# A change to a kernel

A Trainium2 kernel in Tile for eight cores. Each change is traced through the code before it is run; then its result is given, and at the end why.

## The inputs

From the reference program:

~~~python
D_MODEL = 1024
BATCH = 1
SEQ = 512
DEPTH = 1
HEAD_DIM = 64
DSA_GROUPS = ((128, 1), (512, 4), (2048, 16))
DSA_HEADS_PER_GROUP = 4
DSA_HEADS = DSA_HEADS_PER_GROUP * len(DSA_GROUPS)
MOBA_HEADS = 8
MOBA_BLOCK = 256
MOBA_TOPK = 3
MOBA_Q_CHUNK = 64
D_FF = ((8 * D_MODEL // 3 + 127) // 128) * 128
DSA_WIDTH = DSA_HEADS * HEAD_DIM
MOBA_WIDTH = MOBA_HEADS * HEAD_DIM
DSA_OUT = DSA_HEADS_PER_GROUP * HEAD_DIM
IN_WIDTH = 3 * DSA_WIDTH + 3 * MOBA_WIDTH + 2 * D_MODEL
EPS = 1e-6
NEG = -1e30
kernel_name = "hybrid_dilated_moba_macaron"
f32 = jnp.float32
_drawn_inputs = setup_float32
def setup_float32(seed: int = 0) -> dict:
    key = jax.random.key(0)
    ks = jax.random.split(key, 16)
    def dense(k, fan_in, fan_out):
        return jax.random.normal(k, (DEPTH, fan_in, fan_out), f32) * fan_in ** -0.5
    def gain(k):
        return 1.0 + 0.02 * jax.random.normal(k, (DEPTH, D_MODEL), f32)
    return {
        "x": jax.random.normal(ks[0], (BATCH, SEQ, D_MODEL), f32),
        "norm_ffn1": gain(ks[1]),
        "ffn1_gate": dense(ks[2], D_MODEL, D_FF),
        "ffn1_up": dense(ks[3], D_MODEL, D_FF),
        "ffn1_down": dense(ks[4], D_FF, D_MODEL),
        "norm_mix": gain(ks[5]),
        "w_in": dense(ks[6], D_MODEL, IN_WIDTH),
        "w_up_a": dense(ks[7], DSA_OUT, D_MODEL),
        "w_up_b": dense(ks[8], MOBA_WIDTH, D_MODEL),
        "w_out": dense(ks[9], D_MODEL, D_MODEL),
        "norm_ffn2": gain(ks[10]),
        "ffn2_gate": dense(ks[11], D_MODEL, D_FF),
        "ffn2_up": dense(ks[12], D_MODEL, D_FF),
        "ffn2_down": dense(ks[13], D_FF, D_MODEL),
        "norm_final": 1.0 + 0.02 * jax.random.normal(ks[14], (D_MODEL,), f32),
    }
def setup_float32(seed=0):
    import zlib
    import numpy as np
    out = dict(_drawn_inputs(seed))
    spreads = {}
    factors = {'norm_ffn1': 5.979, 'norm_mix': 7.312, 'norm_ffn2': 7.537, 'norm_final': 2.878}
    for name, (base, spread) in spreads.items():
        noise = np.random.default_rng([zlib.crc32(name.encode()), seed]).standard_normal(out[name].shape)
        drawn = base * np.exp(spread * noise) if base else spread * noise
        out[name] = __import__('jax').numpy.asarray(drawn.astype(out[name].dtype))
    for name, factor in factors.items():
        out[name] = (out[name] * factor).astype(out[name].dtype)
    return out
def setup_inputs():
    return {k: jnp.asarray(v).astype(jnp.bfloat16) for k, v in setup_float32(0).items()}
~~~

## The kernel

This version passes the check below. Lines that stand in the diff are not repeated here, as marked.

~~~python
import contextlib
import numpy as np
from concourse import mybir
import concourse.bass as bass
W8 = ("core_a", "core_b", "hbm")
bf = mybir.dt.bfloat16
f16 = mybir.dt.float16
f32 = mybir.dt.float32
AF = mybir.ActivationFunctionType
OP = mybir.AluOpType
AX = mybir.AxisListType
P = 128
FN = (118, 117, 117)
EPS = 1e-6
GROUPS = [list(range(8))]
# ... lines 16 to 23 stand in the diff
def _tables():
    import ml_dtypes
    NEG = -1e30
    row = np.arange(128)
    r, a = row // 32, row % 32
    mask = np.zeros((4, 128, 512), np.float32)
    for T in range(4):
        qpos = 128 * T + 4 * a + r
        kpos = 128 * (T - 1) + np.arange(256)
        d = qpos[:, None] - kpos[None, :]
        mask[T, :, :256] = np.where((d >= 0) & (d <= 128) & (kpos >= 0)[None, :], 0, NEG)
        b = np.arange(128)
        d4 = (32 * T + a)[:, None] - b[None, :]
        mask[T, :, 256:384] = np.where(d4 >= 0, 0, NEG)
# ... lines 38 to 44 stand in the diff
    qa = np.zeros((8, 4, 3, 256), np.float32)
    ka = np.zeros((8, 4, 3, 640), np.float32)
    am = np.zeros((8, 1, 1024), np.float32)
    for c in range(8):
        j, h = c // 2, c % 2
        am[c, 0, :512] = 2.0 ** -(c + 1)
        am[c, 0, 512:] = pos
        for g in range(3):
            s = np.float32(2.0) ** np.float32(-8.0 * (4 * g + j + 1) / 12)
            hi = np.float32(np.float16(s))
            lo = np.float32(s - hi)
            q = rq[2 * h:2 * h + 2].reshape(256)
            qa[c, 0, g], qa[c, 1, g] = hi, lo
            qa[c, 2, g] = qa[c, 3, g] = -q
            kp = pos if g == 0 else rk
            o = 128 if g == 0 else 0
            ka[c, 0, g, o:o + 512] = ka[c, 1, g, o:o + 512] = kp
            ka[c, 2, g, o:o + 512], ka[c, 3, g, o:o + 512] = hi, lo
    h16 = np.float16
    return (mask.astype(ml_dtypes.bfloat16), cb, qa.reshape(8, 4, 768).astype(h16),
            ka.reshape(8, 4, 1920).astype(h16), am.astype(h16))
def kernel(tc, ins, outs):
    nc = tc.nc
    mask_d, cb_d, qa_d, ka_d, am_d = [nc.inline_tensor(t, name=f"ct{i}") for i, t in enumerate(_tables())]
    out = outs[0][0]
    x_d = ins["x"][0]
    V, S, G, T_, SP = nc.vector, nc.scalar, nc.gpsimd, nc.tensor, nc.sync
    ET = mybir.EngineType
    pid = SP.partition_id()
    pj = pid // 2
    pe_pid = T_.partition_id()
    pe_h = pe_pid % 2
    dv_h = V.partition_id() % 2
    dep = mybir.DependencyInfo(mybir.DependencyClass.Sync, mybir.DependencyReason.DATA)
    with contextlib.ExitStack() as st:
        sb = st.enter_context(tc.sbuf_pool(name="sb", bufs=1))
        pp = st.enter_context(tc.psum_pool(name="pp", bufs=8))
        def ps():
            return pp.tile([P, 512], f32, name="ps", tag="ps")
        def t(shape, dt, name):
# ... lines 85 to 106 stand in the diff
            d = SP.dma_start(out=out_, in_=in_)
            if key is not None:
# ... lines 109 to 117 stand in the diff
        G.memset(onesb[:], 1.0)
        nhalf = t([P, 4], f32, "nhalf")
# ... lines 120 to 161 stand in the diff
            G.tensor_tensor(out_ap, m[:, 0:n], nhalf[:, 0:n], OP.pow)
        def rsq_newton(out_ap, ss_ap, n):
            i32 = mybir.dt.int32
            m, y, u = tmp("rsm", 8), tmp("rsy", 8), tmp("rsu", 8)
            a, y0, u = m[:, 0:n], y[:, 0:n], u[:, 0:n]
            V.tensor_scalar(a, ss_ap, 1.0 / 1024, EPS, OP.mult, OP.add)
            V.tensor_single_scalar(y0.bitcast(i32), a.bitcast(i32), 1, OP.logical_shift_right)
            V.tensor_scalar(y0.bitcast(i32), y0.bitcast(i32), -1.0, float(0x5F3759DF), OP.mult, OP.add)
            for it in range(3):
                V.tensor_tensor(u, y0, y0, OP.mult)
# ... lines 172 to 226 stand in the diff
                V.tensor_tensor(a[0:n], sg[0:n], z[0:n, 256:512], OP.mult)
            else:
                gn, un = tmp("gn"), tmp("un")
                r = rb[0:n, H * 256:H * 256 + 256]
                V.tensor_tensor(gn[0:n], z[0:n, 0:256], r, OP.mult)
# ... lines 232 to 276 stand in the diff
            cs = slice(H * 256, H * 256 + 256)
# ... lines 278 to 287 stand in the diff
                    T_.matmul(z[:, 0:256], w[:, k, :], X1[:, k, bass.ds(dyn * 256, 256)], start=(k == 0), stop=(k == 7))
                elif H is None:
                    T_.matmul(z[:], w[:, k, :], X1[:, k, :], start=(k == 0), stop=(k == 7))
                else:
                    T_.matmul(z[:, H * 256:H * 256 + 256], w[:, k, :], X1[:, k, H * 256:H * 256 + 256], start=(k == 0), stop=(k == 7))
        def vals(w, z, blocks, strided):
            for b in blocks:
# ... lines 295 to 347 stand in the diff
        V.tensor_tensor(qkM[0:64, 0:512], zA[0:64, :], rb8[0:64, :], OP.mult)
        for b in range(4):
            S.activation(vN[:, b + 1, :], zE[:, b * 128:(b + 1) * 128], AF.Copy, scale=rc1[:, b:b + 1])
        sm, rs, nm = t([P, 6], f32, "sm"), t([P, 6], f32, "rs"), t([P, 6], f32, "nm")
        pr = {}
        def smax(c, z, n):
            V.tensor_reduce(nm[:, c:c + 1], z[:, 0:n], AX.X, OP.max, negate=True)
        def sexp(c, z, n):
            pr[c] = tmp("pr", 512, f16, 6)
            S.activation(pr[c][:, 0:n], z[:, 0:n], AF.Exp, bias=nm[:, c:c + 1], accum_out=sm[:, c:c + 1])
        dgs = {}
        def sdiag(c):
            V.reciprocal(rs[:, c:c + 1], sm[:, c:c + 1])
            dgs[c] = tmp("dgs", 128, f16, 6)
            V.tensor_scalar_mul(dgs[c][:], id16[:], rs[:, c:c + 1])
        def ptr(c, n):
            zt = ps()
            for b in range(n // 128):
                T_.matmul(zt[:, b * 128:(b + 1) * 128], pr[c][:, b * 128:(b + 1) * 128], dgs[c][:], start=True, stop=True)
            return zt
        pM = t([P, 4, 512], f16, "pM")
        zS = {}
        for q in range(4):
            z = zS[q] = ps()
            n = 128 * (q + 1)
            T_.matmul(z[:, 0:n], qkM[0:65, q * 128:(q + 1) * 128], qkM[0:65, 512:512 + n], start=True, stop=False)
            T_.matmul(z[:, n - 128:n], idb, tri, start=False, stop=True)
        res = "p (b r) -> p r b"
        def kres(g, z, o):
            V.tensor_tensor(kD[0:64, g, 0:512].rearrange("p (r b) -> p r b", r=4), z[o:o + 64, :].rearrange(res, r=4),
                            rb1[o:o + 64, :].rearrange(res, r=4), OP.mult)
        for q in range(2):
            smax(q, zS[q], 128 * (q + 1))
            sexp(q, zS[q], 128 * (q + 1))
        V.tensor_tensor(kD[0:64, 0, 128:640], zB[0:64, :], rb1[0:64, :], OP.mult)
        sdiag(0)
        smax(2, zS[2], 384)
        sexp(2, zS[2], 384)
        sdiag(1)
        smax(3, zS[3], 512)
        sexp(3, zS[3], 512)
        zD = ps()
        proj(wD, zD, dyn=pe_h)
        zt0 = ptr(0, 128)
        zt1 = ptr(1, 256)
        S.copy(pM[:, 0:1, 0:128], zt0[:, 0:128].rearrange("p (b f) -> p b f", f=128))
        S.copy(pM[:, 0:2, 128:256], zt1[:, 0:256].rearrange("p (b f) -> p b f", f=128))
        kres(1, zB, 64)
        sdiag(2)
        kres(2, zC, 0)
        sdiag(3)
        rh8 = t([P, 256], f32, "rh8")
        V.tensor_copy(rh8[:], rb8[:, bass.ds(dv_h * 256, 256)])
        prm = "p (t a r) -> p t r a"
        opm = "p (t r a) -> p t r a"
        V.tensor_tensor(qD[0:64, 2, :].rearrange(opm, t=2, r=4), zC[64:128, bass.ds(dv_h * 256, 256)].rearrange(prm, t=2, r=4),
                        rh8[64:128].rearrange(prm, t=2, r=4), OP.mult)
        for g in range(2):
            V.tensor_tensor(qD[0:64, g, :].rearrange(opm, t=2, r=4), zD[g * 64:g * 64 + 64, 0:256].rearrange(prm, t=2, r=4),
                            rh8[g * 64:g * 64 + 64].rearrange(prm, t=2, r=4), OP.mult)
        zF = ps()
        vals(wF, zF, range(4), True)
        zy0 = ps()
        T_.matmul(zy0[0:64, 0:256], vN[:, 1, 0:64], pM[:, 0, 0:256], start=True, stop=False)
        T_.matmul(zy0[0:64, 128:256], vN[:, 2, 0:64], pM[:, 1, 128:256], start=False, stop=True)
        zt2 = ptr(2, 384)
        zt3 = ptr(3, 512)
        ym = [t([64, 256], f16, f"ym{h}") for h in range(2)]
        V.tensor_copy(ym[0][:], zy0[0:64, 0:256])
        bcast(("ym", 0), YM[0][:], ym[0][:])
        S.copy(pM[:, 0:3, 256:384], zt2[:, 0:384].rearrange("p (b f) -> p b f", f=128))
        V.tensor_copy(pM[:, 0:4, 384:512], zt3[:].rearrange("p (b f) -> p b f", f=128))
        for b in range(4):
            S.activation(vR[:, b, :], zF[:, b * 128:(b + 1) * 128], AF.Copy, scale=rc1[:, 4 + b:5 + b])
        for q in range(2):
            z = zS[4 + q] = ps()
            T_.matmul(z[:], idb, mask[:, q, :], start=True, stop=False)
            T_.matmul(z[:, 0:256], qD[0:68, 0, q * 128:(q + 1) * 128], kD[0:68, 0, bass.ds(pe_h * 256 + 128 * q, 256)], start=False, stop=False)
            for g in (1, 2):
                for r in range(4):
                    T_.matmul(z[32 * r:32 * r + 32, 128 + 128 * g:256 + 128 * g], qD[0:68, g, q * 128 + 32 * r:q * 128 + 32 * r + 32],
                              kD[0:68, g, r * 128:(r + 1) * 128], start=False, stop=(g == 2), tile_position=(0, 32 * r))
            smax(4 + q, z, 512)
            sexp(4 + q, z, 512)
            sdiag(4 + q)
        zy1 = ps()
        for b in range(4):
            o = 128 if b == 3 else 0
            T_.matmul(zy1[0:64, o:256], vN[:, 1 + b, 0:64], pM[:, b, 256 + o:512], start=(b == 0), stop=(b == 3))
        V.tensor_copy(ym[1][:], zy1[0:64, 0:256])
        bcast(("ym", 1), YM[1][:], ym[1][:])
        zGa, zGb = ps(), ps()
        proj(wGa, zGa)
        gza, gzb = t([P, 512], f32, "gza"), t([P, 512], f32, "gzb")
        pD = t([P, 2, 512], f16, "pD")
        zt4 = ptr(4, 512)
        S.copy(pD[:, 0, :], zt4[:])
        proj(wGb, zGb)
        zt5 = ptr(5, 512)
        V.tensor_copy(pD[:, 1, :], zt5[:])
        V.tensor_tensor(gza[:], zGa[:], rb1[:], OP.mult)
        V.tensor_tensor(gzb[:], zGb[:], rb1[:], OP.mult)
        vNf = vN[:].rearrange("p b f -> p (b f)")
        zd = ps()
        for q in range(2):
            for b in range(2):
                T_.matmul(zd[0:64, q * 128:(q + 1) * 128], vNf[:, bass.ds(pe_h * 256 + 128 * (q + b) + 64, 64)], pD[:, q, b * 128:(b + 1) * 128],
                          start=(b == 0), stop=False)
            for g in (1, 2):
                for r in range(4):
                    T_.matmul(zd[0:64, q * 128 + 32 * r:q * 128 + 32 * r + 32], vR[:, r, (g - 1) * 64:g * 64],
                              pD[:, q, 128 + 128 * g + 32 * r:128 + 128 * g + 32 * r + 32], start=False, stop=(g == 2 and r == 3))
        yd = t([64, 256], f16, "yd")
        S.copy(yd[:].rearrange(prm, t=2, r=4), zd[0:64, 0:256].rearrange(opm, t=2, r=4))
        bcast("yd", YA[:], yd[:])
# ... lines 463 to 480 stand in the diff
        m1s = []
        zb = ps()
        for H in range(2):
            for c in range(8):
                T_.matmul(zb[:, H * 256:H * 256 + 256], wub[:, c, :], YM[H][:, c, :], start=(c == 0), stop=(c == 7))
        m1 = t([P, 512], f32, "m1")
        V.scalar_tensor_tensor(m1[:], gzb[:], 1.0, zb[:], OP.add, OP.mult)
        za = [ps(), ps()]
        for H in range(2):
            cs = slice(H * 256, H * 256 + 256)
            for j in range(4):
                T_.matmul(za[H][:, 0:256], wua[:, j, :], YA[:, 2 * j + H, :], start=(j == 0), stop=(j == 3))
            m2 = tmp("m2")
            V.scalar_tensor_tensor(m2[:], gza[:, cs], 1.0, za[H][:, 0:256], OP.add, OP.mult)
            mg = tmp("mg", 256, f16)
# ... lines 496 to 502 stand in the diff
            for k in range(8):
                T_.matmul(zo[:, 0:256], wo[:, k, :], MGF[:, H, k, 0:256], start=(k == 0), stop=(k == 7))
            x2g = tmp("x2g", 256, f16)
            V.scalar_tensor_tensor(x2g[:], zo[:, 0:256], hg2[:], x1g2[:, cs], OP.mult, OP.add)
            bcast(("x2", H), X2[:, H], x2g[:])
            V.scalar_tensor_tensor(x2[:, cs], zo[:, 0:256], 0.5, x1[:, cs], OP.mult, OP.add)
            S.activation(sq2[:, cs], x2[:, cs], AF.Square)
            zc = ps()
            for k in range(2):
                T_.matmul(zc[:, k:k + 1], sq2[:, (2 * H + k) * 128:(2 * H + k + 1) * 128], onesb[:], start=True, stop=True)
# ... lines 513 to 519 stand in the diff
            rc2 = tmp("rc2", 2)
            rsq_pow(rc2[:], ss2t[:], 2)
# ... lines 522 to 562 stand in the diff
~~~

## The check

Each version is built for the chip and then run in the instruction-level simulator with its race detector on. The run must end, and the outputs must be finite and agree with the reference within bounds. A version can fail by a data race, a semaphore race, a deadlock, NaN or inf, wrong values, a read of memory that it has not written, or a refusal by the build. The simulator fills memory that was never written with NaN and refuses most reads of bytes that still belong to an earlier tile. Tile gives a tile its slot at its first write; tiles of one tag take their slots in the order in which the code first writes them, while other ready work may be reordered; a deadlock over slots is found when the kernel is built. The race detector takes semaphore waits and drains, with what follows from them, as order. Queue order serves between TensorE's matmuls and transposes, except in the row-tile case below; on another engine it does not order a compute instruction's write after an earlier compute instruction's read, whatever the distance. It also counts as data races, when nothing orders them, two engines on one PSUM bank and 32-partition quadrant, reads included; two matmuls from different row tiles of one tiling mode into one bank and quadrant; and two Pool instructions in which different Q7 cores both read or both write the same 16 partitions, the cores being counted from each operand's start partition. A wait on an engine's compute instruction covers its earlier compute instructions. Most reads of SBUF or PSUM bytes last written under another tensor's name are refused, padding included.

## Change 1, to the kernel above

~~~diff
--- before.py
+++ after.py
@@ -16,8 +16,8 @@
 def input_shard_spec():
     c = (None, None, W8)
     return {
-        "ffn1_gate": c, "ffn1_up": c, "ffn1_down": c,
-        "ffn2_gate": c, "ffn2_up": c, "ffn2_down": c,
+        "ffn1_gate": c, "ffn1_up": c, "ffn1_down": (None, W8, None),
+        "ffn2_gate": c, "ffn2_up": c, "ffn2_down": (None, W8, None),
         "w_up_a": c, "w_up_b": c, "w_out": c,
         "norm_mix": (None, W8), "norm_ffn2": (None, W8),
     }
@@ -38,7 +38,10 @@
         mask[T, :, 384:512] = np.where((d4 >= 0) & (d4 % 4 == 0), 0, NEG)
     mask = mask.reshape(2, 2, 128, 512).transpose(0, 2, 1, 3).reshape(2, 128, 1024)
     tri = np.where(row[:, None] >= row[None, :], 0, NEG).astype(np.float32)
-    cb = np.concatenate([np.eye(128, dtype=np.float32), tri], 1).astype(ml_dtypes.bfloat16)
+    sel = np.zeros((128, 2, 32), np.float32)
+    for q in range(2):
+        sel[row, q, 16 * q + row % 16] = 1
+    cb = np.concatenate([np.eye(128, dtype=np.float32), tri, sel.reshape(128, 64)], 1).astype(ml_dtypes.bfloat16)
     pos = np.arange(512)
     rq = pos.reshape(4, 32, 4).transpose(0, 2, 1).reshape(4, 128)
     rk = pos.reshape(128, 4).T.reshape(512)
@@ -85,22 +88,26 @@
             return sb.tile(shape, dt, name=name)
         def tmp(name, w=256, dt=f32, bufs=3):
             return sb.tile([P, w], dt, name=name, tag=name, bufs=bufs)
-        A = [[t([P, 8, 256], f16, f"A{i}{h}") for i in range(3)] for h in range(2)]
+        RX = [t([P, 8, 256], f16, f"RX{h}") for h in range(2)]
+        RY = [t([P, 2, 1024], f16, f"RY{h}") for h in range(2)]
+        XR = t([P, 8, 64], f16, "XR")
         X1 = t([P, 8, 512], f16, "X1")
         X2 = t([P, 2, 8, 256], f16, "X2")
         h1 = X2
-        MGF = t([P, 2, 8, 260], f16, "MGF")
-        SS1 = t([P, 8, 8], f32, "SS1")
+        MGF = t([P, 2, 8, 256], f16, "MGF")
+        SS1 = [t([P, 8, 2], f32, "SS10"), t([P, 8, 6], f32, "SS11")]
         SS2 = [t([P, 8, 2], f32, f"SS2{h}") for h in range(2)]
         YM = [t([64, 8, 256], f16, f"YM{h}") for h in range(2)]
         YA = t([64, 8, 256], f16, "YA")
-        shared = A[0] + A[1] + [X1, X2, MGF, SS1, YA] + SS2 + YM
+        shared = RX + RY + [XR, X1, X2, MGF, YA] + SS1 + SS2 + YM
         cc = st.enter_context(tc.collective(replica_groups=GROUPS, shared_outs=[b[:] for b in shared], sems=32))
         sems = list(cc.sems)
         sent = {}
-        def bcast(key, dst, src, pat="R p f -> S p R f"):
+        def bcast(key, dst, src, repeat="R p f -> S p R f", **kw):
             sem = sems.pop(0)
-            n = cc.remote_dma_broadcast_einops(dst, src, remote_sem=sem, repeat=pat)
+            if "rearrange" not in kw:
+                kw["repeat"] = repeat
+            n = cc.remote_dma_broadcast_einops(dst, src, remote_sem=sem, **kw)
             sent[key] = cc.last_trigger
             cc.wait_inc(sem, n, acquire=[dst])
         def load(out_, in_, key=None):
@@ -109,9 +116,9 @@
                 tc.add_manual_dep(d.ins, sent[key].ins.name, dep, reason="paced")
         st.enter_context(tc.manual_schedule(engines={ET.PE, ET.Activation, ET.DVE, ET.SP}))
         zw = t([P, 512], f16, "zw")
-        G.memset(zw[:], 0.0)
+        V.memset(zw[:], 0.0)
         epst = t([P, 1], f32, "epst")
-        G.memset(epst[:], EPS)
+        V.memset(epst[:], EPS)
         ones = t([P, P], f32, "ones")
         G.memset(ones[:], 1.0)
         onesb = t([P, 1], bf, "onesb")
@@ -120,42 +127,41 @@
         G.memset(nhalf[:], -0.5)
         dum = t([P, 1], f32, "dum")
         S.activation(dum[:], epst[:], AF.Silu)
-        wps = pp.tile([P, 512], f32, name="wps", tag="ps")
         def warm(n):
+            wps = ps()
             for _ in range(n):
                 T_.matmul(wps[:], zw[:, 0:128], zw[:], start=True, stop=True)
         xs = t([P, 4, 1024], bf, "xs")
         xv = x_d.rearrange("(t p) f -> p t f", p=P)
-        cb = t([P, 256], bf, "cb")
-        grow = t([10, 128], bf, "grow")
+        cb = t([P, 320], bf, "cb")
+        grow = t([8, 128], bf, "grow")
+        grow2 = t([2, 128], bf, "grow2")
         def wload(name, src, cols=352, tag=None):
             return sb.tile([P, 8, cols], bf, name=name, tag=tag or name), src.rearrange("(a p) f -> p a f", p=P)
         def dload(name, src, key=None):
-            w = sb.tile([P, 8, 3, 128], bf, name=name, tag="wd")
-            s_ = src.rearrange("(R f) c -> R f c", R=8)
-            load(w[0:117], s_[:, 0:351, :].rearrange("R (p i) c -> p R i c", i=3), key)
-            load(w[117:118, :, 0:1, :], s_[:, 351:352, :].rearrange("R (p i) c -> p R i c", i=1), key)
+            w = sb.tile([P, 3, 1024], bf, name=name, tag="wd")
+            load(w[0:117], src[0:351, :].rearrange("(p i) c -> p i c", i=3), key)
+            load(w[117:118, 0:1, :], src[351:352, :].rearrange("(p i) c -> p i c", i=1), key)
             return w
         load(xs[:, 0, :], xv[:, 0, :])
-        S.dma_start(out=cb[:], in_=cb_d[:, :])
+        load(cb[:], cb_d[:, :])
         load(xs[:, 1, :], xv[:, 1, :])
-        S.dma_start(out=grow[0:8, :], in_=ins["norm_ffn1"][0].rearrange("(k p) -> k p", p=P))
-        S.dma_start(out=grow[8:9, :], in_=ins["norm_mix"][:, :])
-        S.dma_start(out=grow[9:10, :], in_=ins["norm_ffn2"][:, :])
+        load(grow[:], ins["norm_ffn1"][0].rearrange("(k p) -> k p", p=P))
         wg1, sg1 = wload("wg1", ins["ffn1_gate"][0], tag="wg")
         load(wg1[:], sg1)
+        wu1, su1 = wload("wu1", ins["ffn1_up"][0], tag="wu")
+        load(wu1[:], su1)
         for i in (2, 3):
             load(xs[:, i, :], xv[:, i, :])
-        wu1, su1 = wload("wu1", ins["ffn1_up"][0], tag="wu")
-        load(wu1[:], su1)
         wd1 = dload("wd1", ins["ffn1_down"][0])
+        S.dma_start(out=grow2[0:1, :], in_=ins["norm_mix"][:, :])
+        S.dma_start(out=grow2[1:2, :], in_=ins["norm_ffn2"][:, :])
         idb, tri = cb[:, 0:128], cb[:, 128:256]
         id16 = t([P, P], f16, "id16")
         V.tensor_copy(id16[:], idb)
         idf = t([P, P], f32, "idf")
-        G.tensor_copy(idf[:], idb)
         id2 = t([P, P], bf, "id2")
-        G.tensor_scalar_mul(id2[:], idb, 2.0)
+        sel16 = t([P, 64], f16, "sel16")
         def rsq_pow(out_ap, ss_ap, n):
             m = tmp("rsm", 8)
             G.tensor_scalar(m[:, 0:n], ss_ap, 1.0 / 1024, EPS, OP.mult, OP.add)
@@ -172,55 +178,57 @@
                 V.scalar_tensor_tensor(u, u, -0.5, a, OP.mult, OP.mult)
                 V.scalar_tensor_tensor(out_ap if it == 2 else y0, u, 1.5, y0, OP.add, OP.mult)
         gall = t([P, 10], f32, "gall")
-        ssx = t([P, 4], f32, "ssx")
+        ssx = t([P, 8], f32, "ssx")
         rx = t([P, 4], f32, "rx")
-        def stat(i):
-            if i % 2 == 0:
-                scr = tmp("scra", 1024, bf, 1)
-                S.activation(scr[:], xs[:, i, :], AF.Square, accum_out=ssx[:, i:i + 1])
-            else:
-                scr = tmp("scrv", 1024, bf, 1)
-                V.scalar_tensor_tensor(scr[:], xs[:, i, :], 1.0, xs[:, i, :], OP.mult, OP.mult, accum_out=ssx[:, i:i + 1])
+        def stat(i, halves=True):
+            h = 512
+            scr = tmp("scra", 512, bf, 2)
+            S.activation(scr[:], xs[:, i, 0:h], AF.Square, accum_out=ssx[:, 2 * i:2 * i + 1])
+            scr = tmp("scrv", 512, bf, 2)
+            V.scalar_tensor_tensor(scr[:], xs[:, i, h:], 1.0, xs[:, i, h:], OP.mult, OP.mult, accum_out=ssx[:, 2 * i + 1:2 * i + 2])
+            sx = tmp("sx", 1)
+            V.tensor_tensor(sx[:], ssx[:, 2 * i:2 * i + 1], ssx[:, 2 * i + 1:2 * i + 2], OP.add)
+            rsq_pow(rx[:, i:i + 1], sx[:], 1)
+        dgx = {}
+        def xdiag(i):
+            dgx[i] = tmp("dg", 128, f16)
+            V.tensor_scalar_mul(dgx[i][:], id16[:], rx[:, i:i + 1])
         def xpose(i):
-            dg = tmp("dg", 128, f16)
-            V.tensor_scalar_mul(dg[:], id16[:], rx[:, i:i + 1])
             zs = []
             for b in range(2):
                 z = ps()
                 for k in range(4):
                     kk = b * 4 + k
-                    T_.matmul(z[:, k * 128:(k + 1) * 128], xs[:, i, kk * 128:(kk + 1) * 128], dg[:], start=True, stop=True)
+                    T_.matmul(z[:, k * 128:(k + 1) * 128], xs[:, i, kk * 128:(kk + 1) * 128], dgx[i][:], start=True, stop=True)
                 zs.append(z)
             H, o = i // 2, (i % 2) * 128
             for k in range(4):
                 S.activation(h1[:, H, k, o:o + 128], zs[0][:, k * 128:(k + 1) * 128], AF.Copy, scale=gall[:, k:k + 1])
-            V.tensor_tensor(h1[:, H, 4:8, o:o + 128], zs[1][:].rearrange("p (k f) -> p k f", k=4),
-                            gall[:, 4:8].unsqueeze(2).to_broadcast([P, 4, 128]), OP.mult)
-        warm(7)
+            return lambda: V.tensor_tensor(h1[:, H, 4:8, o:o + 128], zs[1][:].rearrange("p (k f) -> p k f", k=4),
+                                           gall[:, 4:8].unsqueeze(2).to_broadcast([P, 4, 128]), OP.mult)
+        warm(12)
         stat(0)
         zg = ps()
-        T_.matmul(zg[:, 0:10], grow[:], idb[0:10, 0:10], start=True, stop=True)
-        V.tensor_copy(gall[:], zg[:, 0:10])
-        rsq_pow(rx[:, 0:1], ssx[:, 0:1], 1)
+        T_.matmul(zg[:, 0:8], grow[:], idb[0:8, 0:8], start=True, stop=True)
         stat(1)
-        xpose(0)
-        rsq_pow(rx[:, 1:2], ssx[:, 1:2], 1)
-        xpose(1)
-        stat(2)
-        rsq_pow(rx[:, 2:3], ssx[:, 2:3], 1)
-        stat(3)
-        rsq_pow(rx[:, 3:4], ssx[:, 3:4], 1)
+        xdiag(0)
+        V.tensor_copy(gall[:, 0:8], zg[:, 0:8])
+        e0 = xpose(0)
+        xdiag(1)
+        e0()
+        xpose(1)()
+        V.tensor_copy(idf[:], idb)
+        V.tensor_scalar_mul(id2[:], idb, 2.0)
+        V.tensor_copy(sel16[:], cb[:, 256:320])
         hg = t([P, 1], f32, "hg")
-        V.tensor_scalar_mul(hg[:], gall[:, 8:9], 0.5)
         hg2 = t([P, 1], f32, "hg2")
-        V.tensor_scalar_mul(hg2[:], gall[:, 9:10], 0.5)
         def gu_mm(i, H, rhs, w, z, o):
             n = FN[i]
             for k in range(8):
                 T_.matmul(z[0:n, o:o + 256], w[:, k, i:352:3], rhs[:, H, k, :], start=(k == 0), stop=(k == 7))
         def gu_out(i, H, z, rb, key):
             n = FN[i]
-            a = tmp("a", 256, f16, 4)
+            a = tmp("a", 256, f16, 6)
             sg = tmp("sg")
             if rb is None:
                 S.activation(sg[0:n], z[0:n, 0:256], AF.Silu)
@@ -232,45 +240,61 @@
                 S.activation(sg[0:n], gn[0:n], AF.Silu)
                 V.tensor_tensor(un[0:n], z[0:n, 256:512], r, OP.mult)
                 V.tensor_tensor(a[0:n], sg[0:n], un[0:n], OP.mult)
-            bcast((key, H, i), A[H][i][0:n], a[0:n])
+            return a
         win = ins["w_in"][0].rearrange("(a p) f -> p a f", p=P)
         wA, wB, wC, wD, wE, wF, wGa, wGb = [t([P, 8, 128], bf, n) for n in ("wA", "wB", "wC", "wD", "wE", "wF", "wGa", "wGb")]
         def hl(w, o, base, idx, key):
             load(w[:, :, o:o + 64], win[:, :, bass.ds(idx * 64 + base, 64)], key)
         M0 = 2304
+        for w, o, base, idx in ((wA, 0, M0, pid), (wA, 64, M0 + 512, pid), (wE, 0, M0 + 1024, pid), (wE, 64, 1536, pj),
+                                (wB, 0, 768, pj), (wB, 64, 768 + 256, pj)):
+            hl(w, o, base, idx, None)
         zz = [ps() for _ in range(3)]
+        av = {}
         for i in range(3):
             gu_mm(i, 0, h1, wg1, zz[i], 0)
-        xpose(2)
-        xpose(3)
         for i in range(3):
             gu_mm(i, 0, h1, wu1, zz[i], 256)
-            gu_out(i, 0, zz[i], None, "f1")
-        hl(wA, 0, M0, pid, ("f1", 0, 1))
-        hl(wA, 64, M0 + 512, pid, ("f1", 0, 2))
-        hl(wE, 0, M0 + 1024, pid, ("f1", 0, 2))
-        for i in range(3):
+            if i == 0:
+                stat(2)
+                xdiag(2)
+                av[0, 0] = gu_out(0, 0, zz[0], None, "f1")
+                stat(3)
+                xdiag(3)
+            else:
+                av[0, i] = gu_out(i, 0, zz[i], None, "f1")
+        xpose(2)()
+        xpose(3)()
+        zg2 = ps()
+        T_.matmul(zg2[:, 0:2], grow2[:], idb[0:2, 0:2], start=True, stop=True)
+        V.tensor_copy(gall[:, 8:10], zg2[:, 0:2])
+        V.tensor_scalar_mul(hg[:], gall[:, 8:9], 0.5)
+        V.tensor_scalar_mul(hg2[:], gall[:, 9:10], 0.5)
+        x1 = t([P, 512], f32, "x1")
+        x1g2 = t([P, 512], f32, "x1g2")
+        sq1 = t([P, 512], bf, "sq1")
+        def gu1(i):
             z = ps()
             gu_mm(i, 1, h1, wg1, z, 0)
             gu_mm(i, 1, h1, wu1, z, 256)
-            gu_out(i, 1, z, None, "f1")
-            if i == 0:
-                hl(wE, 64, 1536, pj, ("f1", 1, 0))
-            if i == 1:
-                hl(wB, 0, 768, pj, ("f1", 1, 1))
-        hl(wB, 64, 768 + 256, pj, ("f1", 1, 2))
-        hl(wC, 0, 768 + 512, pj, ("f1", 1, 2))
-        x1 = t([P, 512], f32, "x1")
-        x1g2 = t([P, 512], f32, "x1g2")
-        sq1 = t([P, 512], bf, "sq1")
-        for H in range(2):
+            av[1, i] = gu_out(i, 1, z, None, "f1")
+        def down1(H):
+            pt = sb.tile([P, 8, 256], f16, name="pt", tag="pt", bufs=2)
+            for b in range(4):
+                z = ps()
+                for i in range(3):
+                    n = FN[i]
+                    for d in range(2):
+                        c0 = (2 * b + d) * 128
+                        T_.matmul(z[:, d * 256:d * 256 + 256], wd1[0:n, i, c0:c0 + 128], av[H, i][0:n], start=(i == 0), stop=(i == 2))
+                (S.copy if b % 2 == 0 else V.tensor_copy)(pt[:, 2 * b:2 * b + 2, :].rearrange("p s f -> p (s f)"), z[:])
+            bcast(("rs1", H), RX[H][:], pt[:], rearrange="R p S f -> S p R f")
+        def red1(H):
             z = ps()
-            for i in range(3):
-                n = FN[i]
-                for R in range(8):
-                    T_.matmul(z[:, 0:256], wd1[0:n, R, i, :], A[H][i][0:n, R, :], start=(i == 0 and R == 0), stop=False)
             for k in range(2):
-                T_.matmul(z[:, k * 128:(k + 1) * 128], xs[:, 2 * H + k, bass.ds(pe_pid * 128, 128)], id2[:], start=False, stop=(k == 1))
+                T_.matmul(z[:, k * 128:(k + 1) * 128], xs[:, 2 * H + k, bass.ds(pe_pid * 128, 128)], id2[:], start=True, stop=False)
+            for R in range(8):
+                T_.matmul(z[:, 0:256], id16[:], RX[H][:, R, :], start=False, stop=(R == 7))
             x1g = tmp("x1g", 256, f16, 2)
             S.activation(x1g[:], z[:, 0:256], AF.Copy, scale=hg[:])
             bcast(("x1", H), X1[:, :, H * 256:H * 256 + 256], x1g[:])
@@ -278,10 +302,29 @@
             S.activation(sq1[:, cs], z[:, 0:256], AF.Square, scale=0.5)
             V.tensor_scalar_mul(x1[:, cs], z[:, 0:256], 0.5)
             V.tensor_scalar_mul(x1g2[:, cs], x1[:, cs], gall[:, 9:10])
-            if H == 0:
-                hl(wC, 64, 512, pj, ("x1", 0))
-                hl(wD, 0, 0, pj, ("x1", 0))
-        S.activation(dum[:], epst[:], AF.Exp)
+        def ss1(H):
+            zs = ps()
+            for k in range(2):
+                c0 = (2 * H + k) * 128
+                T_.matmul(zs[:, k:k + 1], sq1[:, c0:c0 + 128], onesb[:], start=True, stop=True)
+            n = 2
+            if H == 1:
+                n = 6
+                for k in range(4):
+                    T_.matmul(zs[:, 2 + k:3 + k], sq1[:, k:512:4], onesb[:], start=True, stop=True)
+            cs1 = tmp("cs1", 6)
+            V.tensor_copy(cs1[:, 0:n], zs[:, 0:n])
+            bcast(("ss1", H), SS1[H][:], cs1[:, 0:n])
+        gu1(0)
+        down1(0)
+        gu1(1)
+        gu1(2)
+        for w, o, base, idx in ((wC, 0, 768 + 512, pj), (wC, 64, 512, pj), (wF, 0, 1536 + 256, pj), (wF, 64, 1536 + 512, pj),
+                                (wD, 0, 0, pj), (wD, 64, 256, pj)):
+            hl(w, o, base, idx, ("rs1", 0))
+        red1(0)
+        down1(1)
+        ss1(0)
         def proj(w, z, H=None, dyn=None):
             for k in range(8):
                 if dyn is not None:
@@ -295,53 +338,54 @@
                 for k in range(8):
                     l = X1[:, k, b:512:4] if strided else X1[:, k, b * 128:(b + 1) * 128]
                     T_.matmul(z[:, b * 128:(b + 1) * 128], l, w[:, k, :], start=(k == 0), stop=(k == 7))
-        zs = ps()
-        for k in range(4):
-            T_.matmul(zs[:, k:k + 1], sq1[:, k * 128:(k + 1) * 128], onesb[:], start=True, stop=True)
-        for k in range(4):
-            T_.matmul(zs[:, 4 + k:5 + k], sq1[:, k:512:4], onesb[:], start=True, stop=True)
-        cs1 = t([P, 8], f32, "cs1")
-        V.tensor_copy(cs1[:], zs[:, 0:8])
-        bcast("ss1", SS1[:], cs1[:])
-        hl(wD, 64, 256, pj, "ss1")
-        hl(wF, 0, 1536 + 256, pj, "ss1")
-        hl(wF, 64, 1536 + 512, pj, "ss1")
         mask = t([P, 2, 512], bf, "mask")
         qD = t([P, 3, 256], f16, "qD")
         kD = t([P, 3, 640], f16, "kD")
         qkM = t([P, 1024], f16, "qkM")
-        load(qkM[64:65, :], am_d[bass.ds(pid, 1), :, :].rearrange("o p f -> p (o f)"), "ss1")
-        load(qD[64:68, :, :], qa_d[bass.ds(pid, 1), :, :].rearrange("o p f -> p (o f)").rearrange("p (t f) -> p t f", t=3), "ss1")
-        load(kD[64:68, :, :], ka_d[bass.ds(pid, 1), :, :].rearrange("o p f -> p (o f)").rearrange("p (t f) -> p t f", t=3), "ss1")
-        load(mask[:], mask_d[bass.ds(pid % 2, 1), :, :].rearrange("o p f -> p (o f)").rearrange("p (t f) -> p t f", t=2), "ss1")
-        load(wGa[:], win[:, :, bass.ds(pid * 128 + 3840, 128)], "ss1")
-        load(wGb[:], win[:, :, bass.ds(pid * 128 + 4864, 128)], "ss1")
+        load(qkM[64:65, :], am_d[bass.ds(pid, 1), :, :].rearrange("o p f -> p (o f)"), ("x1", 0))
+        load(qD[64:68, :, :], qa_d[bass.ds(pid, 1), :, :].rearrange("o p f -> p (o f)").rearrange("p (t f) -> p t f", t=3), ("x1", 0))
+        load(kD[64:68, :, :], ka_d[bass.ds(pid, 1), :, :].rearrange("o p f -> p (o f)").rearrange("p (t f) -> p t f", t=3), ("x1", 0))
+        load(mask[:], mask_d[bass.ds(pid % 2, 1), :, :].rearrange("o p f -> p (o f)").rearrange("p (t f) -> p t f", t=2), ("x1", 0))
+        load(wGa[:], win[:, :, bass.ds(pid * 128 + 3840, 128)], ("x1", 0))
+        load(wGb[:], win[:, :, bass.ds(pid * 128 + 4864, 128)], ("x1", 0))
         G.memset(kD[0:64, 0, 0:128], 0.0)
         vN = t([P, 5, 128], f16, "vN")
         vR = t([P, 4, 128], f16, "vR")
         G.memset(vN[:, 0, :], 0.0)
-        zA, zE, zB = ps(), ps(), ps()
-        proj(wA, zA, 0)
-        vals(wE, zE, (0, 1), False)
-        proj(wB, zB, 0)
-        proj(wA, zA, 1)
-        vals(wE, zE, (2, 3), False)
-        proj(wB, zB, 1)
         def rdiag(r4, n, zr):
             for k in range(n):
                 d = tmp("dgr", 128, f32, 4)
                 V.tensor_scalar_mul(d[:], idf[:], r4[:, k:k + 1])
                 T_.matmul(zr[:, k * 128:(k + 1) * 128], ones[:], d[:], start=True, stop=True)
-        sst = t([P, 8], f32, "sst")
-        V.tensor_reduce(sst[:], SS1[:].rearrange("p r k -> p k r"), AX.X, OP.add)
         rc1 = t([P, 8], f32, "rc1")
-        rsq_newton(rc1[:], sst[:], 8)
-        zr = ps()
-        rdiag(rc1, 4, zr)
         rb1 = t([P, 512], f32, "rb1")
         rb8 = t([P, 512], f32, "rb8")
-        S.activation(rb8[:], zr[:], AF.Copy, scale=0.125)
-        V.tensor_copy(rb1[:], zr[:])
+        def rstd1(H):
+            n = 6 if H else 2
+            sst = tmp("sst", 6)
+            V.tensor_reduce(sst[:, 0:n], SS1[H][:].rearrange("p r k -> p k r"), AX.X, OP.add)
+            o = rc1[:, 2 * H:2 * H + n]
+            if H:
+                rsq_newton(o, sst[:, 0:n], n)
+            else:
+                rsq_pow(o, sst[:, 0:n], n)
+            zr = ps()
+            rdiag(rc1[:, 2 * H:2 * H + 2], 2, zr)
+            cs = slice(H * 256, H * 256 + 256)
+            S.activation(rb8[:, cs], zr[:, 0:256], AF.Copy, scale=0.125)
+            V.tensor_copy(rb1[:, cs], zr[:, 0:256])
+        zA, zE, zB = ps(), ps(), ps()
+        proj(wA, zA, 0)
+        vals(wE, zE, (0, 1), False)
+        rstd1(0)
+        red1(1)
+        S.activation(dum[:], epst[:], AF.Exp)
+        proj(wB, zB, 0)
+        ss1(1)
+        proj(wA, zA, 1)
+        vals(wE, zE, (2, 3), False)
+        proj(wB, zB, 1)
+        rstd1(1)
         zC = ps()
         proj(wC, zC)
         V.tensor_tensor(qkM[0:64, 512:1024], zA[64:128, :], rb1[64:128, :], OP.mult)
@@ -463,18 +507,18 @@
         S.activation(gza[:], gza[:], AF.Tanh, scale=0.5)
         S.activation(gzb[:], gzb[:], AF.Tanh, scale=0.5)
         wub = t([64, 8, 128], bf, "wub")
-        load(wub[:], ins["w_up_b"][0].rearrange("(c p) f -> p c f", p=64), "ss1")
+        load(wub[:], ins["w_up_b"][0].rearrange("(c p) f -> p c f", p=64), ("ss1", 1))
         wua = t([64, 4, 128], bf, "wua")
-        load(wua[:], ins["w_up_a"][0].rearrange("(c p) f -> p c f", p=64), "ss1")
+        load(wua[:], ins["w_up_a"][0].rearrange("(c p) f -> p c f", p=64), ("ss1", 1))
         wo, so = wload("wo", ins["w_out"][0], 128)
-        load(wo[:], so, "ss1")
+        load(wo[:], so, ("ss1", 1))
         wg2, sg2 = wload("wg2", ins["ffn2_gate"][0], tag="wg")
-        load(wg2[:], sg2, "ss1")
+        load(wg2[:], sg2, ("ss1", 1))
         wu2, su2 = wload("wu2", ins["ffn2_up"][0], tag="wu")
         load(wu2[:], su2, ("ym", 0))
         wd2 = dload("wd2", ins["ffn2_down"][0], "yd")
-        gfr = t([P, 128], bf, "gfr")
-        load(gfr[:], ins["norm_final"][bass.ds(pid * 128, 128)].partition_broadcast(P), "yd")
+        gfr = t([32, 1024], bf, "gfr")
+        load(gfr[:], ins["norm_final"][:].partition_broadcast(32), "yd")
         S.activation(dum[:], epst[:], AF.Silu)
         x2 = t([P, 512], f32, "x2")
         sq2 = t([P, 512], bf, "sq2")
@@ -496,7 +540,7 @@
             V.tensor_tensor(mg[:], m1[:, cs], m2[:], OP.add)
             bcast(("mg", H), MGF[:, H, :, 0:256], mg[:])
         rb2 = t([P, 512], f32, "rb2")
-        x2d = t([P, 512], f16, "x2d")
+        x2d = t([P, 8, 2, 2, 16], f16, "x2d")
         for H in range(2):
             cs = slice(H * 256, H * 256 + 256)
             zo = ps()
@@ -513,7 +557,10 @@
             cs2 = tmp("cs2", 2)
             V.tensor_copy(cs2[:], zc[:, 0:2])
             bcast(("ss2", H), SS2[H][:], cs2[:])
-            V.tensor_scalar_mul(x2d[:, cs], x2[:, cs], 2.0)
+            for q in range(2):
+                c0 = (2 * H + q) * 128
+                V.tensor_scalar_mul(x2d[:, :, H, q, :], x2[:, c0:c0 + 128].rearrange("p (s a) -> p s a", s=8), 2.0)
+        bcast("xr", XR[:], x2d[:].rearrange("p s h q a -> p s (h q a)"), rearrange="R p S f -> S p R f")
         def rstd2(H):
             ss2t = tmp("ss2t", 2)
             V.tensor_reduce(ss2t[:], SS2[H][:].rearrange("p r k -> p k r"), AX.X, OP.add)
@@ -522,41 +569,55 @@
             zr2 = ps()
             rdiag(rc2, 2, zr2)
             V.tensor_copy(rb2[:, H * 256:H * 256 + 256], zr2[:, 0:256])
-        for H in range(2):
-            zz = [ps() for _ in range(3)]
-            gu_mm(0, H, X2, wg2, zz[0], 0)
-            gu_mm(0, H, X2, wu2, zz[0], 256)
-            rstd2(H)
-            gu_out(0, H, zz[0], rb2, "f2")
-            for i in (1, 2):
-                gu_mm(i, H, X2, wg2, zz[i], 0)
-                gu_mm(i, H, X2, wu2, zz[i], 256)
-                gu_out(i, H, zz[i], rb2, "f2")
-        msg = t([P, 2, 260], bf, "msg")
-        fins = []
-        for H in range(2):
-            zf = [ps() for _ in range(2)]
+        def gu2(H, i):
+            z = ps()
+            gu_mm(i, H, X2, wg2, z, 0)
+            gu_mm(i, H, X2, wu2, z, 256)
+            if i == 0:
+                rstd2(H)
+            av[H, i] = gu_out(i, H, z, rb2, "f2")
+        def down2(H):
+            pf = sb.tile([P, 2, 1024], f16, name="pf", tag="pt", bufs=2)
             for q in range(2):
-                T_.matmul(zf[q][:, 0:128], x2d[:, (2 * H + q) * 128:(2 * H + q + 1) * 128], id16[:], start=True, stop=False)
-            for i in range(3):
-                n = FN[i]
+                for c in range(2):
+                    z = ps()
+                    for i in range(3):
+                        n = FN[i]
+                        T_.matmul(z[:], av[H, i][0:n, q * 128:(q + 1) * 128], wd2[0:n, i, c * 512:c * 512 + 512], start=(i == 0), stop=(i == 2))
+                    (S.copy if c == 0 else V.tensor_copy)(pf[:, q, c * 512:c * 512 + 512], z[:])
+            bcast(("rs2", H), RY[H][:], pf[:], rearrange="R (S a) q c -> S (R a) q c")
+        def fin(H):
+            zr = [ps(), ps()]
+            for R in range(8):
+                o = (R % 4) * 128
+                T_.matmul(zr[R // 4][0:32, o:o + 128], XR[:, R, H * 32:H * 32 + 32], id16[:], start=True, stop=False)
+            for c in range(2):
                 for q in range(2):
-                    for R in range(8):
-                        T_.matmul(zf[q][:, 0:128], A[H][i][0:n, R, q * 128:(q + 1) * 128], wd2[0:n, R, i, :], start=False, stop=(i == 2 and R == 7))
+                    T_.matmul(zr[c][0:32, :], sel16[:, q * 32:q * 32 + 32], RY[H][:, q, c * 512:c * 512 + 512], start=False, stop=(q == 1))
+            zgf = tmp("zgf", 1024, f32, 1)
+            sf, rf, mf = tmp("sf", 2), tmp("rf", 1), tmp("mf", 2)
+            for c in range(2):
+                cs = slice(c * 512, c * 512 + 512)
+                junk = tmp("junk", 512, bf, 2)
+                S.activation(junk[0:32], zr[c][0:32, :], AF.Square, scale=0.5, accum_out=sf[0:32, c:c + 1])
+                V.scalar_tensor_tensor(zgf[0:32, cs], zr[c][0:32, :], 0.5, gfr[0:32, cs], OP.mult, OP.mult)
+            G.tensor_scalar(mf[0:32, 0:1], sf[0:32, 0:1], 1.0 / 1024, EPS, OP.mult, OP.add)
+            G.scalar_tensor_tensor(mf[0:32, 1:2], sf[0:32, 1:2], 1.0 / 1024, mf[0:32, 0:1], OP.mult, OP.add)
+            G.tensor_tensor(rf[0:32], mf[0:32, 1:2], nhalf[0:32, 0:1], OP.pow)
+            o = tmp("o", 1024, bf, 2)
+            S.activation(o[0:32, 0:512], zgf[0:32, 0:512], AF.Copy, scale=rf[0:32])
+            V.tensor_scalar_mul(o[0:32, 512:1024], zgf[0:32, 512:1024], rf[0:32])
+            F = MGF[:, H].rearrange("p r f -> p (r f)").bitcast(bf).rearrange("p (q f) -> p q f", q=2)
+            bcast(("fin", H), F, o[0:32], repeat="R (q a) c -> S (R a) q c", sizes={"q": 2})
             for q in range(2):
-                o = q * 130
-                junk = tmp("junk", 128, bf, 2)
-                V.scalar_tensor_tensor(msg[:, H, o:o + 128], zf[q][:, 0:128], 0.5, gfr[:], OP.mult, OP.mult)
-                S.activation(junk[:], zf[q][:, 0:128], AF.Square, scale=0.5, accum_out=msg[:, H, o + 128:o + 130].bitcast(f32))
-            bcast(("fin", H), MGF[:, H].bitcast(f32), msg[:, H].bitcast(f32))
-        for H in range(2):
-            fv = MGF[:, H].bitcast(bf).rearrange("p r (q f) -> p r q f", q=2)
-            sf, rf = tmp("sf", 2), tmp("rf", 2)
-            for q in range(2):
-                V.tensor_reduce(sf[:, q:q + 1], fv[:, :, q, 128:130].bitcast(f32).rearrange("p r o -> p (r o)"), AX.X, OP.add)
-            rsq_newton(rf[:], sf[:], 2)
-            for q in range(2):
-                o = tmp("o", 1024, bf, 4)
-                V.tensor_scalar_mul(o[:].rearrange("p (r f) -> p r f", r=8), fv[:, :, q, 0:128], rf[:, q:q + 1])
                 r0 = (2 * H + q) * 128
-                SP.dma_start(out=out[r0:r0 + 128, :], in_=o[:])
+                SP.dma_start(out=out[r0:r0 + 128, :], in_=F[:, q, :])
+        for i in range(3):
+            gu2(0, i)
+        gu2(1, 0)
+        down2(0)
+        gu2(1, 1)
+        gu2(1, 2)
+        down2(1)
+        fin(0)
+        fin(1)
~~~

### Trace

1. The diff in order.
 - `input_shard_spec`: the two down weights are now split on their rows.
 - `cb` gains 64 selector columns (256 to 320).
 - Shared buffers: the six `A` go. `RX` (2), `RY` (2), `XR` and a split `SS1` come, and `MGF` narrows to 256. `bcast` takes a `rearrange`.
 - `zw` and `epst` memsets move to Vector. `warm` takes a `ps` tile. `grow` splits into `grow` and `grow2`. `wd` becomes [P,3,1024].
 - `stat` is split across engines, `xdiag` is taken out of `xpose`, `gall` is filled in two parts, and tag `a` has 6 buffers.
 - FFN1 down becomes partial products (`down1`), an exchange into `RX`, and a sum (`red1`). `ss1` and `rstd1` go by half.
 - `x2d` is reordered and sent to `XR`.
 - FFN2 down becomes `down2`, `RY` and `fin`, which sends the final rows through `MGF`.

2. Weight slices. `dload` reads `src[0:351, :]` as 117 partitions by 3, then row 351 into partition 117, entry 0. `FN = (118, 117, 117)` reads partition 117 only at i=0, which is the entry loaded. `w[:, k, i:352:3]` gives feature 3p+i at partition p, matching `(p i)`. Indices agree.

3. Startup. `grow` rows 0 to 7 give `gall[:, 0:8]` before `xpose(0)` uses it. `grow2` gives `gall[:, 8:10]` before `hg` and `hg2`. `idf`, `id2` and `sel16` are copied after `cb` arrives and before `rdiag`, `red1` and `fin`. `ssx` columns 2i and 2i+1 are both written before their sum. No unwritten byte appears here.

4. Slots. Do eight `ps` tiles suffice in program order? In FFN1 three `zz` are held, `xpose(2)` and `xpose(3)` ask for two each, and `zg2` for one: 3+4+1 = 8 even if nothing had been released. Later `zA` and `zE` stay live while `rstd1(0)`, `red1(1)` and `ss1(1)` each take one, and `zB` is live by `ss1(1)`; `zC` joins after. `fin` takes two, `down2` one at a time. For tag `a`, six values `av[0,0..2]` and `av[1,0..2]` fit in 6 slots; FFN2 reuses them after `down1(1)`. Tag `pt` has two slots, and four tiles come in order, each freed by its send. No cycle is seen.

5. Semaphores. Sends: rs1 2, x1 2, ss1 2, ym 2, yd 1, mg 2, x2 2, ss2 2, xr 1, rs2 2, fin 2, which is 20 of 32, and each pops its own. Can a peer's `fin` write land in `MGF` while this core still reads it for `zo`? A peer's `fin(H)` reads `RY[H]`, which needs this core's `down2(H)`, issued on TensorE after the `zo` matmuls; the `zo` reads precede on the same queue. That closes.

6. Geometry of the last exchange. `pf` partition is 16S+a, and `"R (S a) q c -> S (R a) q c"` puts core R's share at partition 16R+a. `sel[row, q, 16 * q + row % 16] = 1` sums the eight R into output row 16q+a. `x2d` orders columns as s, H, q, a, so `XR[:, R, H*32:H*32+32]` has 32 columns in the same q, a order. `F` is 2048 bf16 per partition, viewed as q by 1024, and rows 16R+a return to token 16R+a. The mapping is right.

7. Accumulation in `down1`. The loop is i outside, d inside, both d in one bank:
 `T_.matmul(z[:, d * 256:d * 256 + 256], wd1[0:n, i, c0:c0 + 128], av[H, i][0:n], start=(i == 0), stop=(i == 2))`.
 Question: do two open groups share a zero region? By hand for b=0: i=0, d=0 starts, writing columns 0:256 and setting their bits. i=0, d=1 starts in the same 2 KiB bank and the same four quadrants. The Trainium skill's PSUM page states that a first matmul clears the bits of the whole bank on the quadrants written, leaving the data. So columns 0:256 keep data with clear bits. i=1, d=0 has `start=False`, finds clear bits and overwrites; the i=0 part, 118 of 352 features, is gone. i=2, d=0 adds to i=1 alone. For d=1 all three parts remain. The same holds at b=1 up to b=3. Thus every even 128-column chunk, on every core, for both H, loses about a third of its partial sum.

8. `red1`. k=0 starts on columns 0:128, then k=1 starts on 128:256 and clears k=0's bits. The first `id16` matmul over 0:256 with `start=False` overwrites 0:128 with RX share R=0. The residual `2x` vanishes for the first 128 tokens of each half. The earlier code started once over 0:256 and added both k with `start=False`.

9. `fin`. For each of the two banks, R%4 = 0, 1, 2, 3 all start at columns 0, 128, 256, 384. After the fourth only 384:512 keeps set bits. `sel16` at q=0 with `start=False` overwrites 0:384, so the residual is lost for six of the eight R chunks. `down2` has one 512-wide group per bank and is sound; `zd` finishes q=0 before q=1 starts, so it is sound too.

10. Could the loss give NaN? The lost terms leave ordinary finite data; variance stays positive with `EPS`, so the results are finite. The engine order of these matmuls is TensorE queue order, so no race is reported, and the skill notes no error is raised for a cleared group.

11. Remaining: Pool's new `scalar_tensor_tensor` uses SBUF operands on partitions 0 to 31 only, aligned with its neighbours' cores. `fin` PSUM reads by ScalarE and VectorE on one bank are ordered by Tile. No space concern: six 4 KiB `A` tiles leave, and 17 KiB of shared buffers, 8 KiB of `pt` and small tiles arrive.

12. Weighing: steps 7 to 9 occur on every schedule and drop a third of half the FFN1 down output and much of both residuals. No build fault or hang was found ahead of them. The forecast is finite but wrong outputs.

Verdict before the run: it gives wrong values (chance of passing: 10 in 100).

### Result

The version was refused by the build.

~~~text
ValueError: I-1292: Engine Pool is invalid for TensorScalarPtr instruction. Must be DVE. A scalar_tensor_tensor runs only on the Vector engine (DVE), and the compiler refuses the program. Use nc.vector.scalar_tensor_tensor
~~~

## Trying a fix

The message says that the Pool engine has no TensorScalarPtr form and that `scalar_tensor_tensor` runs only on DVE. The change introduced one such call on Pool, in `fin`: `G.scalar_tensor_tensor(mf[0:32, 1:2], ...)`. Step 11 looked only at its partitions. A repair must give `rf` the same value, (sf0 + sf1)/1024 + EPS raised to -0.5, through Pool forms that the kernel already uses: `tensor_tensor` and `tensor_scalar`. That keeps the whole chain on Pool. The other printed `scalar_tensor_tensor` calls are on `V`. Behind this refusal stand the faults of trace steps 7, 8 and 9: a later `start=True` clears written-bits of columns in the same bank whose sum is still open. `down1` is to finish d=0 before it opens d=1. `red1` and `fin` have to start each bank once, with the matmul that covers the whole width.

~~~diff
--- before.py
+++ after.py
@@ -283,7 +283,7 @@
             for b in range(4):
                 z = ps()
-                for i in range(3):
-                    n = FN[i]
-                    for d in range(2):
+                for d in range(2):
+                    for i in range(3):
+                        n = FN[i]
                         c0 = (2 * b + d) * 128
                         T_.matmul(z[:, d * 256:d * 256 + 256], wd1[0:n, i, c0:c0 + 128], av[H, i][0:n], start=(i == 0), stop=(i == 2))
@@ -292,8 +292,8 @@
         def red1(H):
             z = ps()
+            for R in range(8):
+                T_.matmul(z[:, 0:256], id16[:], RX[H][:, R, :], start=(R == 0), stop=False)
             for k in range(2):
-                T_.matmul(z[:, k * 128:(k + 1) * 128], xs[:, 2 * H + k, bass.ds(pe_pid * 128, 128)], id2[:], start=True, stop=False)
-            for R in range(8):
-                T_.matmul(z[:, 0:256], id16[:], RX[H][:, R, :], start=False, stop=(R == 7))
+                T_.matmul(z[:, k * 128:(k + 1) * 128], xs[:, 2 * H + k, bass.ds(pe_pid * 128, 128)], id2[:], start=False, stop=(k == 1))
             x1g = tmp("x1g", 256, f16, 2)
             S.activation(x1g[:], z[:, 0:256], AF.Copy, scale=hg[:])
@@ -589,10 +589,10 @@
         def fin(H):
             zr = [ps(), ps()]
+            for c in range(2):
+                for q in range(2):
+                    T_.matmul(zr[c][0:32, :], sel16[:, q * 32:q * 32 + 32], RY[H][:, q, c * 512:c * 512 + 512], start=(q == 0), stop=False)
             for R in range(8):
                 o = (R % 4) * 128
-                T_.matmul(zr[R // 4][0:32, o:o + 128], XR[:, R, H * 32:H * 32 + 32], id16[:], start=True, stop=False)
-            for c in range(2):
-                for q in range(2):
-                    T_.matmul(zr[c][0:32, :], sel16[:, q * 32:q * 32 + 32], RY[H][:, q, c * 512:c * 512 + 512], start=False, stop=(q == 1))
+                T_.matmul(zr[R // 4][0:32, o:o + 128], XR[:, R, H * 32:H * 32 + 32], id16[:], start=False, stop=(R % 4 == 3))
             zgf = tmp("zgf", 1024, f32, 1)
             sf, rf, mf = tmp("sf", 2), tmp("rf", 1), tmp("mf", 2)
@@ -602,6 +602,6 @@
                 S.activation(junk[0:32], zr[c][0:32, :], AF.Square, scale=0.5, accum_out=sf[0:32, c:c + 1])
                 V.scalar_tensor_tensor(zgf[0:32, cs], zr[c][0:32, :], 0.5, gfr[0:32, cs], OP.mult, OP.mult)
-            G.tensor_scalar(mf[0:32, 0:1], sf[0:32, 0:1], 1.0 / 1024, EPS, OP.mult, OP.add)
-            G.scalar_tensor_tensor(mf[0:32, 1:2], sf[0:32, 1:2], 1.0 / 1024, mf[0:32, 0:1], OP.mult, OP.add)
+            G.tensor_tensor(mf[0:32, 0:1], sf[0:32, 0:1], sf[0:32, 1:2], OP.add)
+            G.tensor_scalar(mf[0:32, 1:2], mf[0:32, 0:1], 1.0 / 1024, EPS, OP.mult, OP.add)
             G.tensor_tensor(rf[0:32], mf[0:32, 1:2], nhalf[0:32, 0:1], OP.pow)
             o = tmp("o", 1024, bf, 2)
~~~

Pool now gets only instruction forms it already runs in `rsq_pow`, on partitions 0 to 31 of SBUF. Each PSUM sum keeps its bits until its last matmul, and the slot counts and tiles are unchanged. The refusal came before slots and semaphores were examined, so a deadlock, a race around the reused `MGF`, or a broadcast pattern fault could still show. Those paths read as sound, which makes a pass more likely than not. Chance of passing: 70 in 100.

The patched version passed the check.

The run confirms that the patched version builds and passes; it was not run on a chip. The patch cures the fault for the check. No run tested the `start` hunks alone. "have to" is too strong: one start on each bank's first matmul, even a narrow one, suffices. "only its partitions" is false: step 11 also named SBUF. "must" is too strong for Pool forms: the message itself offers `nc.vector.scalar_tensor_tensor`, which would give the same value. `rsq_pow` has no `OP.add` `tensor_tensor`. Residual matmuls lose their place ahead of `RX` and `RY`.

## Why change 1 failed

The deciding rule is the builder's: Pool does not accept `scalar_tensor_tensor`, wherever its operands lie. Before the change `fin` did not exist. The final root was taken by `rsq_newton`, whose `scalar_tensor_tensor` calls are on `V`, and the arithmetic of `rsq_pow` on `G` kept to `tensor_scalar` and a `tensor_tensor` with `OP.pow`.

The patch computes the same quantity up to rounding, with the refused instruction gone from Pool, so nothing is merely silenced.

On a chip. The build refuses this version, so no program exists and nothing reaches a chip.

The trace in hindsight. Step 11 went wrong: it checked memory and partitions and assumed that the engine supports the instruction. Step 12's "No build fault or hang was found" inherited that assumption. The printed code gave a warning: `stat`, `rsq_newton` and `m1` all issue this operation on `V`, while the printed `G` arithmetic keeps to `tensor_scalar`, `tensor_scalar_mul` and `tensor_tensor`.

Steps 7 to 9 named a second fault. It follows from the PSUM page, and the counts hold: 118 of 352 features, 128 tokens per half, six of eight chunks. Its wrong values were not seen in a run, since the build stopped first; the patched version has it mended.

To carry over. When a change adds an instruction on the Pool engine, check that the engine accepts that instruction at all before checking its memory and partitions; `scalar_tensor_tensor` is accepted only on Vector.
